# A change to a kernel

A Trainium2 kernel in raw Bass. Each change is traced through the code before it is run; then its result is given, and at the end why.

## The inputs

From the reference program:

~~~python
D_MODEL = 1024
BATCH = 1
SEQ = 1024
DEPTH = 1
DEC_BATCH = 1
DEC_SEQ = 64
PAST_LEN = 1024
CHUNK = 64
WINDOW = 128
WINDOW_CHUNKS = WINDOW // CHUNK
HEAD_DIM = 64
ATTN_HEADS = 8
KV_HEADS = 2
ATTN_GROUP = ATTN_HEADS // KV_HEADS
RET_HEADS = 8
RET_HEAD_DIM = 64
ATTN_WIDTH = ATTN_HEADS * HEAD_DIM
KV_WIDTH = KV_HEADS * HEAD_DIM
RET_WIDTH = RET_HEADS * RET_HEAD_DIM
MIX_WIDTH = ATTN_WIDTH + RET_WIDTH
IN_WIDTH = ATTN_WIDTH + 2 * KV_WIDTH + 4 * RET_WIDTH
PEER_HEADS = 8
PEER_KEYS = 128
PEER_EXPERTS = PEER_KEYS * PEER_KEYS
PEER_QDIM = 256
PEER_HALF = PEER_QDIM // 2
PEER_TOPK = 16
PEER_BLOCK = 128
EPS = 1e-6
NEG_INF = -1e30
kernel_name = "hymba_swa_retention_peer_stream_step"
_drawn_inputs = setup_inputs
def setup_inputs(seed: int = 0) -> dict:
    key = jax.random.key(seed)
    ks = jax.random.split(key, 18)
    f32 = jnp.float32
    nrm = lambda k, shape, scale: jax.random.normal(k, shape, f32) * scale
    return {
        "x_prompt": nrm(ks[0], (BATCH, SEQ, D_MODEL), 1.0),
        "x_sample": nrm(ks[1], (DEC_BATCH, DEC_SEQ, D_MODEL), 1.0),
        "cache_attn_k": nrm(ks[2], (DEPTH, DEC_BATCH, WINDOW, KV_HEADS, HEAD_DIM), 1.0),
        "cache_attn_v": nrm(ks[3], (DEPTH, DEC_BATCH, WINDOW, KV_HEADS, HEAD_DIM), 1.0),
        "state_ret": nrm(ks[4], (DEPTH, DEC_BATCH, RET_HEADS, RET_HEAD_DIM, RET_HEAD_DIM), 1.0),
        "attn_norm_g": 1.0 + nrm(ks[5], (DEPTH, D_MODEL), 0.01),
        "w_in": nrm(ks[6], (DEPTH, D_MODEL, IN_WIDTH), D_MODEL ** -0.5),
        "attn_sinks": nrm(ks[7], (DEPTH, ATTN_HEADS), 0.5),
        "ret_norm_g": 1.0 + nrm(ks[8], (DEPTH, RET_WIDTH), 0.01),
        "w_out": nrm(ks[9], (DEPTH, MIX_WIDTH, D_MODEL), MIX_WIDTH ** -0.5),
        "ffn_norm_g": 1.0 + nrm(ks[10], (DEPTH, D_MODEL), 0.01),
        "peer_w_q": nrm(ks[11], (DEPTH, D_MODEL, PEER_HEADS * PEER_QDIM), D_MODEL ** -0.5),
        "peer_sub_keys": nrm(ks[12], (DEPTH, PEER_HEADS, 2, PEER_KEYS, PEER_HALF), PEER_HALF ** -0.5),
        "peer_u": nrm(ks[13], (DEPTH, PEER_EXPERTS, D_MODEL), D_MODEL ** -0.5),
        "peer_v": nrm(ks[14], (DEPTH, PEER_EXPERTS, D_MODEL), 0.5),
        "final_norm_g": 1.0 + nrm(ks[15], (D_MODEL,), 0.01),
    }
def setup_inputs(seed=0):
    import zlib
    import numpy as np
    out = dict(_drawn_inputs(seed))
    spreads = {}
    factors = {'attn_sinks': 77.236, 'ret_norm_g': 55.908, 'final_norm_g': 187.697, 'ffn_norm_g': 20.294}
    for name, (base, spread) in spreads.items():
        noise = np.random.default_rng([zlib.crc32(name.encode()), seed]).standard_normal(out[name].shape)
        drawn = base * np.exp(spread * noise) if base else spread * noise
        out[name] = __import__('jax').numpy.asarray(drawn.astype(out[name].dtype))
    for name, factor in factors.items():
        out[name] = (out[name] * factor).astype(out[name].dtype)
    return out
~~~

## The kernel

This version passes the check below. Parts that the changes do not touch are left out, as marked.

~~~python
from contextlib import ExitStack
import numpy as np
import concourse.bass as bass
from concourse import mybir
ALU = mybir.AluOpType
ACT = mybir.ActivationFunctionType
F32 = mybir.dt.float32
I32 = mybir.dt.int32
U32 = mybir.dt.uint32
AX_X = mybir.AxisListType.X
P = 128
D = 1024
KC = D // P
CHUNK = 64
WINDOW = 128
HD = 64
HEADS = 8
KVH = 2
RH = 8
AW = HEADS * HD
KVW = KVH * HD
RW = RH * HD
IN_W = AW + 2 * KVW + 4 * RW
C_KA, C_VA = AW, AW + KVW
C_QR = AW + 2 * KVW
C_KR, C_VR, C_GT = C_QR + RW, C_QR + 2 * RW, C_QR + 3 * RW
PH = 8
NKEY = 128
TOPK = 16
HC = 2 * PH
EPS = 1e-6
SLOTS = PH * TOPK
PROMPT_BLOCKS = 8
NBLK = PROMPT_BLOCKS + 1
SAMPLE = PROMPT_BLOCKS
MASKED_DIST = 1e30 * 256
WCOLS = 256
N_IN, N_OUT, N_Q = IN_W // WCOLS, D // WCOLS, 2 * PH * 128 // WCOLS
PIECES = N_IN + N_OUT + N_Q
WRING = 3
EARLY = 8
EARLY_LOADS = EARLY + 2
UXBUF = 2
UBUF = 4
VBUF = 5
WORK = 6144
RING = 14
SLOPES = [2.0 ** (-8.0 * (h + 1) / HEADS) for h in range(HEADS)]
def rows(b):
    return CHUNK if b == SAMPLE else P
def u_slots(b):
    return SLOTS // 2 if b == SAMPLE else SLOTS
def u_before(b):
    return SLOTS * b
def v_before(b):
    return P * b
def v_token(b, i):
    groups = rows(b) // 32
    return 32 * (i % groups) + i // groups
PHASES = [
# ... lines 61 to 67 left out
def place(b):
    return 2 if b == 0 else next(blocks.index(b) for blocks, _ in PHASES if b in blocks)
def sharing(b):
    return [c for c in range(b + 1) if place(c) == place(b)]
QUAD = 4
PIECE = 16
LEAD = 8
def v_quads(b):
    return rows(b) // QUAD
def quads_before(b):
    return P * b // QUAD
def pieces_before(b):
    return P * b // PIECE
# ... lines 81 to 105 left out
def plan():
    prev, out = (None, None), []
    for _, segs in PHASES:
        items = []
        for seg in segs:
            items += seg_items(prev, seg)
            prev = seg
        out.append(items)
    out[-1].append(("final", prev[1], 0))
    return out
PLAN = plan()
def gather_order():
    order = {}
    for items in PLAN:
        for kind, b, k in items:
            if kind == "u":
                order["u", u_before(b) + k] = len(order)
            elif kind == "v":
                order["v", v_before(b) + k] = len(order)
    return order
class Pace:
    NORM, PIECE, ATTN, PEER = 6, 3.6, 55, 105
    SPARE = 6
# ... lines 129 to 141 left out
        for n, (kind, u, _) in enumerate(items):
# ... lines 143 to 147 left out
    def slot(self, step, n, part=0.0):
        at = self.base[step] + self.width[step] * (n - self.done.get(step, 0) + part)
        n = int(at / self.total * (self.slots - self.SPARE)) if self.slots else 0
        return max([n] + [end for start, end in self.floors if at >= start])
def shape_constants():
# ... lines 153 to 174 left out
    iota = np.tile(np.arange(TOPK), (P, 1))
# ... lines 176 to 178 left out
CONST_WIDTHS = [WINDOW + P, RH * P, RH // 2 * P, 2 * RH, RH, TOPK, P]
def hymba_peer_program(nc, x_prompt, x_sample, cache_attn_k, cache_attn_v, state_ret, attn_norm_g, w_in,
# ... lines 181 to 185 left out
    def w_piece(n):
        if n < N_IN:
            view, n = w_views[0], n
        elif n < N_IN + N_OUT:
            view, n = w_views[1], n - N_IN
        else:
            view, n = w_views[2], n - N_IN - N_OUT
        return view[:, :, n * WCOLS:(n + 1) * WCOLS]
    def x_rows(b):
        return x_sample[0] if b == SAMPLE else x_prompt[0, b * P:(b + 1) * P, :]
    def y_rows(b):
        return y_sample[0] if b == SAMPLE else y_prompt[0, b * P:(b + 1) * P, :]
    x1_dram = nc.dram_tensor("x1_scratch", (NBLK, P, D), F32).ap()
    with ExitStack() as ctx:
        def sb(name, shape, dt=F32):
            return ctx.enter_context(nc.sbuf_tensor(name, shape, dt))
        def sem(name):
            return ctx.enter_context(nc.semaphore(name))
# ... lines 204 to 216 left out
        wbuf = sb("wbuf", [P, WRING, KC, WCOLS])
        keysT = sb("keysT", [P, HC, NKEY])
        ring = sb("ring", [P, RING, D])
# ... lines 220 to 222 left out
        actT = sb("actT", [P, 2, KC, P])
        wide = sb("wide", [P, 2 * IN_W])
        early = ring[:, 2:5, :].rearrange("p r n -> p (r n)")
        x_of = {0: ring[:, 0, :]}
        act_of = {0: ring[:, 1, :].rearrange("p (k t) -> p k t", t=P)}
        proj_of, pq_of = {0: early[:, 0:IN_W]}, {0: early[:, 0:HC * P]}
        for blocks, _ in PHASES[1:]:
# ... lines 230 to 235 left out
        def part(n):
            off[0] += n
            assert off[0] <= WORK
            return work[:, off[0] - n:off[0]]
        KW = WINDOW + P
# ... lines 241 to 254 left out
        pqT = part(HC * P).rearrange("p (c t) -> p c t", t=P)
        sims = part(HC * NKEY).rearrange("p (c n) -> p c n", n=NKEY)
# ... lines 257 to 290 left out
        ps = ctx.enter_context(nc.psum_tensor("ps", [P, 8, 512], F32))
        B_UX, B_ACC = 4, 6
        ux_ps = ps[:, B_UX:B_UX + 2, :].rearrange("p a n -> p (a n)")
        consts_in = sem("consts_in")
        cache_in = sem("cache_in")
        keys_in = sem("keys_in")
        x_landed = [sem(f"x_landed{g}") for g in range(3)]
        w_landed = [sem(f"w_landed{i}") for i in range(WRING)]
        x1_stored = [sem(f"x1_stored{g}") for g in range(3)]
        sample_packed = sem("sample_packed")
        x1_in = sem("x1_in")
# ... lines 302 to 312 left out
        h_ready, h_tr, hT_ready = sem("h_ready"), sem("h_tr"), sem("hT_ready")
# ... lines 314 to 324 left out
        out_done, x1_ready = sem("out_done"), sem("x1_ready")
        sq2_ready, ms2_ready, sd2_ready = sem("sq2_ready"), sem("ms2_ready"), sem("sd2_ready")
        h2_ready, h2_tr, h2T_ready = sem("h2_ready"), sem("h2_tr"), sem("h2T_ready")
        q_done, q_ready = sem("q_done"), sem("q_ready")
        pq_tr, pqT_ready = sem("pq_tr"), sem("pqT_ready")
        sims_done, sims_ready = sem("sims_done"), sem("sims_ready")
# ... lines 331 to 333 left out
        expert_tr, expertT_ready = sem("expert_tr"), sem("expertT_ready")
# ... lines 335 to 342 left out
            def __init__(self, item):
                self.item = item
            def phase(self, n):
                blocks, _ = PHASES[n]
                self.pace, self.todo, self.at = Pace(blocks, PLAN[n]), PLAN[n], 0
            def upto(self, n):
                while self.at < min(n, len(self.todo)):
                    self.item(*self.todo[self.at])
                    self.at += 1
            def step(self, name, n, part=0.0):
                self.upto(self.pace.slot(name, n, part))
            def rest(self):
                self.upto(len(self.todo))
        class Chain:
            def __init__(self, eng, own):
                self.eng, self.own, self.count, self.last = eng, own, {}, None
            def put(self, ins, signal=None):
                signal = signal or self.own
                ins.then_inc(signal, 1)
                self.count[signal.name] = self.count.get(signal.name, 0) + 1
                self.last = (signal, self.count[signal.name])
            def settle(self):
                self.eng.wait_ge(*self.last)
        following = PHASES[1][0]
        early_h = {3: 0, 6: 1}
        order = gather_order()
        gathers = {n: kind for kind, n in order.items()}
        def await_tile(eng, kind, n):
            at = order[kind, n]
            eng.wait_ge(landed[at % RING], 16 * (at // RING + 1))
            return ring[:, at % RING, :]
        def nothing(*_):
            pass
        @block.sync
        def _(sp):
            def load_piece(blocks, n):
                b0, G = blocks[0], len(blocks)
                m = n - WRING
                if m < 0 and b0:
                    sp.wait_ge(q_done, N_Q * b0)
                elif 0 <= m < N_IN:
                    sp.wait_ge(in_done, N_IN * b0 + (m + 1) * G)
                elif N_IN <= m < N_IN + N_OUT:
                    sp.wait_ge(out_done, N_OUT * b0 + (m - N_IN + 1) * G)
                elif m >= 0:
                    sp.wait_ge(q_done, N_Q * b0 + (m - N_IN - N_OUT + 1) * G)
                sp.dma_start(wbuf[:, n % WRING], w_piece(n)).then_inc(w_landed[n % WRING], 16)
            def stream(blocks, ns):
                b0, G = blocks[0], len(blocks)
                for n in ns:
                    m = n - WRING
                    if m < 0:
                        load_piece(blocks, n)
                        continue
                    name, first = (("w_in", 0) if m < N_IN else ("w_out", N_IN) if m < N_IN + N_OUT
                                   else ("w_q", N_IN + N_OUT))
                    if m == N_IN:
                        for g, b in enumerate(blocks):
                            if b >= SAMPLE - 1:
                                th.step("attn", g, 1.0)
                                store_window_and_state(b)
                    if m == N_IN + N_OUT:
                        for g, b in enumerate(blocks):
                            th.step("norm2", g)
                            T = rows(b)
                            sp.wait_ge(x1_ready, N_OUT * b0 + (N_OUT - 1) * G + g + 1)
                            sp.dma_start(x1_dram[b, 0:T, :], x_of[b][0:T, :]).then_inc(x1_stored[place(b)], 16)
                    th.step(name, (m - first) * G + G - 1, 0.5)
                    load_piece(blocks, n)
            def load_x(b):
                g, users = place(b), sharing(b)
                if len(users) > 1:
                    sp.wait_ge(h2_ready, users[-2] + 1)
                    sp.wait_ge(x1_stored[g], 16 * (len(users) - 1))
                sp.dma_start(x_of[b][0:rows(b), :], x_rows(b)).then_inc(x_landed[g], 16)
            def store_window_and_state(b):
                T = rows(b)
# ... lines 420 to 434 left out
            for n_phase, (blocks, _) in enumerate(PHASES):
                th.phase(n_phase)
                th.upto(1)
                G = len(blocks)
# ... lines 439 to 442 left out
                if b0 == 0:
                    load_x(0)
                    sp.dma_start(const[:], tables).then_inc(consts_in, 16)
                    for t, src in ((g_attn, attn_norm_g[0]), (g_ffn, ffn_norm_g[0]), (g_ret, ret_norm_g[0]),
                                   (sinks, attn_sinks[0]), (g_fin, final_norm_g)):
                        sp.dma_start(t[:], src.partition_broadcast(P)).then_inc(consts_in, 16)
                    sp.dma_start(sims[:, :, :], peer_sub_keys[0].rearrange("h c n d -> n (h c) d")
                                 ).then_inc(keys_in, 16)
                    sp.dma_start(cache_k[:], cache_attn_k[0, 0].rearrange("t h d -> t (h d)")).then_inc(cache_in, 16)
                    sp.dma_start(cache_v[:], cache_attn_v[0, 0].rearrange("t h d -> t (h d)")).then_inc(cache_in, 16)
                    old = state_ret[0, 0].rearrange("(a e) d f -> e d a f", e=2)
                    for e in range(2):
                        half = slice(HD * e, HD * e + HD)
                        sp.dma_start(state_s[half, :, :], old[e]).then_inc(cache_in, 16)
                if b0 == 0:
                    stream(blocks, range(N_IN))
                    for b in following:
                        load_x(b)
                    stream(blocks, range(N_IN, PIECES))
                    stream(following, range(EARLY_LOADS))
                elif blocks == PHASES[1][0]:
                    stream(blocks, range(EARLY_LOADS, PIECES))
# ... lines 465 to 469 left out
                if blocks[-1] == SAMPLE:
                    th.step("peer", G - 1, 0.98)
                    sp.wait_ge(expert_ready, 2 * NBLK)
                    low, high = slice(0, 64), slice(64, 128)
                    for buf, i, cols in ((u_idx, SAMPLE % UBUF, high), (u_gate, SAMPLE % UBUF, high),
                                         (u_x, SAMPLE % UXBUF, slice(0, D))):
                        width = cols.stop - cols.start
                        sp.dma_start(buf[high, i, 0:width], buf[low, i, cols]).then_inc(sample_packed, 16)
                th.rest()
            sp.wait_ge(y_stored, 16 * NBLK)
            sp.wait_ge(side_stored, 16 * 10)
            for b in (0, PROMPT_BLOCKS - 1, SAMPLE):
                sp.wait_ge(x1_stored[place(b)], 16 * len(sharing(b)))
        @block.gpsimd
        def _(pool):
            pool.memset(spread[:], 0.0).then_inc(cleared, 1)
            pool.memset(weight[:], 0.0).then_inc(cleared, 1)
            pool.memset(state[:, :, :], 0.0).then_inc(cleared, 1)
            def gather(at, table, idx):
                if at >= RING:
                    kind, n = gathers[at - RING]
                    if kind == "u":
                        pool.wait_ge(dots_done, n + 1)
                    else:
                        pool.wait_ge(summed, n // QUAD + 1)
                pool.indirect_dma_start(ring[:, at % RING, :], None, table,
                                        bass.IndirectOffsetOnAxis(ap=idx, axis=0)).then_inc(landed[at % RING], 16)
            def item(kind, b, k):
                if kind == "u":
                    i, n = b % UBUF, u_before(b) + k
                    if b == 0 and k == 0:
                        pool.wait_ge(first_experts, 1)
                        pool.wait_ge(x1_stored[place(0)], 16)
                    if k == (SLOTS // 2 if b == 0 else 0):
                        pool.wait_ge(expert_ready, 2 * b + 1)
                        if b == SAMPLE:
                            pool.wait_ge(sample_packed, 48)
                    gather(order["u", n], u_table, u_idx[:, i, k:k + 1])
                elif kind == "v":
                    i, n, t = b % VBUF, v_before(b) + k, v_token(b, k)
                    if k == 0:
                        pool.wait_ge(expertT_ready, b + 1)
                    gather(order["v", n], v_table, v_idx[:, i, t:t + 1])
            th = Threader(item)
            for n_phase, (blocks, _) in enumerate(PHASES):
                th.phase(n_phase)
                th.rest()
        @block.scalar
        def _(act):
            ch = Chain(act, act_step)
            copy = nc.scalar.copy
            def item(kind, b, k):
                if kind == "v" and k == 0:
                    act.wait_ge(x1_stored[place(b)], 16 * len(sharing(b)))
                    if b:
                        act.wait_ge(y_stored, 16 * b)
# ... lines 526 to 564 left out
            def final(v):
                T = rows(v)
                act.wait_ge(fin_ms, v + 1)
                ch.put(nc.scalar.activation(fin_s[0:T, 2:3], fin_s[0:T, 1:2], ACT.Sqrt), fin_sd)
                act.wait_ge(y_ready, v + 1)
                act.dma_start(y_rows(v), x1_v[0:T, :]).then_inc(y_stored, 16)
            def square_sum(b, g, ms, sd, sq):
                T = rows(b)
                if ch.last:
                    ch.settle()
                ch.put(nc.scalar.activation(junk[0:T, :], x_of[b][0:T, :], ACT.Square,
                                            accum_out=norm_s[0:T, g:g + 1]), sq)
                act.wait_ge(ms, b + 1)
                ch.put(nc.scalar.activation(norm_s[0:T, 4 + g:5 + g], norm_s[0:T, 2 + g:3 + g], ACT.Sqrt), sd)
            def four(bank, T):
                return ps[:, bank, :].rearrange("p (c t) -> p c t", c=4)[:, :, 0:T]
            def squares_1(blocks):
                for g, b in enumerate(blocks):
                    th.step("norm1", g)
                    act.wait_ge(x_landed[place(b)], 16 * len(sharing(b)))
                    if b == 0:
                        act.wait_ge(cleared, 3)
                    square_sum(b, g, ms1_ready, sd1_ready, sq1_ready)
            def h_copied(g, b):
                T = rows(b)
                th.step("norm1", g, 0.5)
                for i in range(2):
                    act.wait_ge(h_tr, 2 * b + i + 1)
                    ch.put(copy(act_of[b][:, 4 * i:4 * i + 4, 0:T], four(i, T)), hT_ready)
            def projected(blocks, pieces):
                G = len(blocks)
                for p in pieces:
                    for g, b in enumerate(blocks):
                        m = p * G + g
                        th.step("w_in", m, 0.5)
                        act.wait_ge(in_done, N_IN * blocks[0] + m + 1)
                        T = rows(b)
                        dst, src = proj_of[b][0:T, p * WCOLS:(p + 1) * WCOLS], ps[0:T, 2 + m % 2, 0:WCOLS]
                        if p < KVH:
                            dst = proj_of[b][0:T, 0:AW].rearrange("p (j v d) -> p j v d", v=KVH, d=HD)[:, :, p, :]
                            src = src.rearrange("p (j d) -> p j d", d=HD)
                        ch.put(copy(dst, src), proj_ready)
            th = Threader(item)
            for n_phase, (blocks, _) in enumerate(PHASES):
                th.phase(n_phase)
                G = len(blocks)
# ... lines 611 to 627 left out
                for g, b in enumerate(blocks):
                    T = rows(b)
# ... lines 630 to 677 left out
                for g, b in enumerate(blocks):
                    th.step("norm2", g)
                    act.wait_ge(x1_ready, N_OUT * b0 + (N_OUT - 1) * G + g + 1)
                    square_sum(b, g, ms2_ready, sd2_ready, sq2_ready)
                for g, b in enumerate(blocks):
                    T = rows(b)
# ... lines 684 to 691 left out
                for p in range(N_Q):
                    for g, b in enumerate(blocks):
                        m = p * G + g
                        th.step("w_q", m, 0.5)
                        act.wait_ge(q_done, N_Q * b0 + m + 1)
                        ch.put(copy(pq_of[b][0:rows(b), p * WCOLS:(p + 1) * WCOLS],
                                    ps[0:rows(b), 2 + m % 2, 0:WCOLS]), q_ready)
                        if b == 0 and m in early_h:
                            h_copied(early_h[m], following[early_h[m]])
                for g, b in enumerate(blocks):
                    T = rows(b)
                    th.step("peer", g)
                    if b:
                        act.wait_ge(expert_ready, 2 * b)
                    for i in range(4):
                        act.wait_ge(pq_tr, 4 * b + i + 1)
                        ch.put(copy(pqT[:, 4 * i:4 * i + 4, 0:T], four(i, T)), pqT_ready)
                    for i in range(4):
                        act.wait_ge(sims_done, 4 * b + i + 1)
                        ch.put(copy(sims[0:T, 4 * i:4 * i + 4, :], four(i, P)[0:T]), sims_ready)
                    if b == 0:
                        projected(following, range(EARLY - 2))
                    th.step("peer", g, 0.85)
                    act.wait_ge(gdiff_ready, b + 1)
# ... lines 716 to 720 left out
        def _(dve):
            ch = Chain(dve, vec_step)
            v_ = nc.vector
            def item(kind, b, k):
                if kind == "u":
                    dot(b, k)
                elif kind == "weights":
                    weights(b)
                elif kind == "final":
                    final(b)
            def dot(u, k):
                n = u_before(u) + k
                if k == 0:
                    dve.wait_ge(ux_ready, u + 1)
                    if u:
                        dve.wait_ge(weight_ready, u)
                row = await_tile(dve, "u", n)
                ch.put(v_.tensor_tensor_reduce(out=row, in0=row, in1=ux_ps, scale=1.0, scalar=0.0,
                                               op0=ALU.mult, op1=ALU.add, accum_out=hidden[:, k:k + 1]), dots_done)
# ... lines 740 to 755 left out
            def final(v):
                T = rows(v)
# ... lines 758 to 772 left out
            def norm(b, g, sq, ms, sd, gain, out, out_sem):
                T = rows(b)
                dve.wait_ge(sq, b + 1)
                ch.put(v_.tensor_scalar(norm_s[0:T, 2 + g:3 + g], norm_s[0:T, g:g + 1], 1.0 / D, EPS,
                                        ALU.mult, ALU.add), ms)
                dve.wait_ge(sd, b + 1)
                ch.put(v_.reciprocal(norm_s[0:T, 6 + g:7 + g], norm_s[0:T, 4 + g:5 + g]))
                ch.settle()
                def last():
                    ch.put(v_.scalar_tensor_tensor(out=out[0:T, :], in0=x_of[b][0:T, :],
                                                   scalar=norm_s[0:T, 6 + g:7 + g], in1=gain[0:T, :],
                                                   op0=ALU.mult, op1=ALU.mult), out_sem)
                return last
            def norm_1(blocks):
                for g, b in enumerate(blocks):
                    th.step("norm1", g)
                    last = norm(b, g, sq1_ready, ms1_ready, sd1_ready, g_attn, h_nat, h_ready)
                    if b:
                        dve.wait_ge(h_tr, 2 * b)
                        dve.wait_ge(mix_tr, 2 * blocks[0])
                    last()
            def per_head(ap, T, n):
                return ap[0:T, :].unsqueeze(2).broadcast_to([T, HEADS, n])
            def top16(values, best, where, T, count, tick):
                for half in range(2):
                    out = slice(8 * half, 8 * half + 8)
                    ch.settle()
                    for c in range(count):
                        ch.put(v_.max(best[0:T, c, out], values[0:T, c, :]))
                        tick()
                    ch.settle()
                    for c in range(count):
                        ch.put(v_.max_index(where[0:T, c, out], best[0:T, c, out], values[0:T, c, :]))
                        tick()
                    if half == 0:
                        ch.settle()
                        for c in range(count):
                            ch.put(v_.match_replace(values[0:T, c, :], best[0:T, c, out], values[0:T, c, :], -3.0e38))
                            tick()
            th = Threader(item)
            dve.wait_ge(consts_in, 16 * 6)
            for n_phase, (blocks, _) in enumerate(PHASES):
                th.phase(n_phase)
                G = len(blocks)
# ... lines 817 to 822 left out
                for g, b in enumerate(blocks):
                    T = rows(b)
# ... lines 825 to 917 left out
                for p in range(N_OUT):
                    for g, b in enumerate(blocks):
                        m = p * G + g
                        th.step("w_out", m, 0.5)
                        T = rows(b)
                        dve.wait_ge(out_done, N_OUT * b0 + m + 1)
                        x = x_of[b][0:T, p * WCOLS:(p + 1) * WCOLS]
                        ch.put(v_.tensor_tensor(x, x, ps[0:T, 2 + m % 2, 0:WCOLS], ALU.add), x1_ready)
# ... lines 926 to 930 left out
                        dve.wait_ge(ux_ready, b - UXBUF + 1)
                    last()
                if b0 == 0:
                    norm_1(following)
                for g, b in enumerate(blocks):
                    T = rows(b)
                    th.step("peer", g, 0.1)
                    ticks = [0]
                    def tick():
                        ticks[0] += 1
                        if ticks[0] % 4 == 0:
                            th.step("peer", g, 0.1 + 0.6 * ticks[0] / (5 * (HC + PH)))
                    dve.wait_ge(sims_ready, 4 * b + 4)
                    if b >= UBUF:
                        dve.wait_ge(dots_done, u_before(b - UBUF) + u_slots(b - UBUF))
                        dve.wait_ge(weight_ready, b - UBUF + 1)
                    if b:
                        dve.wait_ge(expert_tr, b)
                    for h0, h1 in ((0, PH // 2), (PH // 2, PH)) if b == 0 else ((0, PH),):
                        H, c0, c1, e0, e1 = h1 - h0, 2 * h0, 2 * h1, TOPK * h0, TOPK * h1
                        top16(sims[:, c0:c1, :], top_v[:, c0:c1, :], top_i[:, c0:c1, :], T, 2 * H, tick)
                        ch.settle()
                        ch.put(v_.tensor_copy(top_f[0:T, c0:c1, :], top_i[0:T, c0:c1, :]))
                        pair = top_v[0:T, c0:c1, :].rearrange("p (h s) k -> p h s k", s=2)
# ... lines 955 to 1007 left out
        def _(pe):
            def item(kind, b, k):
                if kind == "v" and k % QUAD == QUAD - 1:
                    quad(b, k // QUAD)
                elif kind == "weights":
                    pe.wait_ge(weight_ready, b + 1)
                    pe.transpose(ps[:, B_UX, 0:P], weight[:], ident).then_inc(weight_tr, 1)
            def quad(v, q):
# ... lines 1016 to 1021 left out
                for c in range(2):
                    for i, (t, tile) in enumerate(zip(tokens, tiles)):
                        j = 32 * (t // 32)
                        at = 32 * ((QUAD * q + i) % (2 * PIECE)) + 31 - t % 32
                        mm = pe.matmul(ps[j:j + 32, B_ACC + c, :], spread[:, at:at + 32],
                                       tile[:, 512 * c:512 * c + 512], start=(t % 32 == 0),
                                       stop=(t % 32 == 31), skip_group_check=True)
                mm.then_inc(summed, 1)
            def transposed(bank, T, src, count, signal, width=P):
                for c in range(count):
                    mm = pe.transpose(ps[0:width, bank, c * P:c * P + T], src(c), ident[0:T, 0:T])
                mm.then_inc(signal, 1)
            def h_transposed(g, b, free, count):
                T = rows(b)
                th.step("norm1", g, 0.5)
                pe.wait_ge(h_ready, b + 1)
                if b:
                    pe.wait_ge(hT_ready, 2 * b)
                    pe.wait_ge(free, count)
                for i in range(2):
                    transposed(i, T, lambda c: h_nat[0:T, (4 * i + c) * P:(4 * i + c + 1) * P], 4, h_tr)
            def project(blocks, grp, pieces):
                G = len(blocks)
                for p in pieces:
                    for g, b in enumerate(blocks):
                        m = p * G + g
                        th.step("w_in", m)
                        pe.wait_ge(hT_ready, 2 * b + 2)
                        if m >= 2:
                            pe.wait_ge(proj_ready, N_IN * blocks[0] + m - 1)
                        product(grp, "w_in", 0, p, m, b, in_done)
            def product(grp, name, first, p, m, b, signal):
                n, T = first + p, rows(b)
                pe.wait_ge(w_landed[n % WRING], 16 * (grp * len(range(n % WRING, PIECES, WRING)) + n // WRING + 1))
                for k in range(KC):
                    if k == KC // 2:
                        th.step(name, m, 0.5)
                    mm = pe.matmul(ps[0:T, 2 + m % 2, 0:WCOLS], act_of[b][:, k, 0:T], wbuf[:, n % WRING, k, :],
                                   start=(k == 0), stop=(k == KC - 1))
                mm.then_inc(signal, 1)
            th = Threader(item)
            pe.wait_ge(consts_in, 16 * 6)
            grp = 0
            for n_phase, (blocks, _) in enumerate(PHASES):
                th.phase(n_phase)
                G = len(blocks)
# ... lines 1068 to 1086 left out
                for g, b in enumerate(blocks):
                    T = rows(b)
# ... lines 1089 to 1169 left out
                for p in range(N_OUT):
                    for g, b in enumerate(blocks):
# ... lines 1172 to 1174 left out
                        if m >= 2:
                            pe.wait_ge(x1_ready, N_OUT * b0 + m - 1)
                        product(grp, "w_out", N_IN, p, m, b, out_done)
                for g, b in enumerate(blocks):
                    T = rows(b)
# ... lines 1180 to 1182 left out
                    if g:
                        pe.wait_ge(h2T_ready, 2 * b)
                    for i in range(2):
                        transposed(i, T, lambda c: u_x[0:T, b % UXBUF, (4 * i + c) * P:(4 * i + c + 1) * P], 4, h2_tr)
                for p in range(N_Q):
                    for g, b in enumerate(blocks):
                        m = p * G + g
                        th.step("w_q", m)
                        pe.wait_ge(h2T_ready, 2 * b + 2)
                        if m < 2:
                            pe.wait_ge(x1_ready, N_OUT * (b0 + G))
                        else:
                            pe.wait_ge(q_ready, N_Q * b0 + m - 1)
                        product(grp, "w_q", N_IN + N_OUT, p, m, b, q_done)
                        if b == 0 and m in early_h:
                            h_transposed(early_h[m], following[early_h[m]], h2T_ready, 2)
                for g, b in enumerate(blocks):
                    T = rows(b)
                    th.step("peer", g)
                    pe.wait_ge(q_ready, N_Q * (b0 + G))
                    pe.wait_ge(h2T_ready, 2 * (b0 + G))
                    if b == 0:
                        pe.wait_ge(hT_ready, 2 * (following[-1] + 1))
                    if g:
                        pe.wait_ge(sims_ready, 4 * b)
                        pe.wait_ge(expertT_ready, b)
                    for i in range(4):
                        transposed(i, T, lambda c: pq_of[b][0:T, (4 * i + c) * P:(4 * i + c + 1) * P], 4, pq_tr)
                    pe.wait_ge(pqT_ready, 4 * b + 4)
                    for c in range(HC):
                        mm = pe.matmul(ps[0:T, c // 4, (c % 4) * P:(c % 4 + 1) * P], pqT[:, c, 0:T], keysT[:, c, :],
                                       start=True, stop=True)
                        if c % 4 == 3:
                            mm.then_inc(sims_done, 1)
                    if b == 0:
                        pe.wait_ge(sims_ready, 4)
                        project(following, grp + 1, range(EARLY))
                    th.step("peer", g, 0.95)
                    pe.wait_ge(expert_ready, 2 * b + 1)
# ... lines 1222 to 1224 left out
_INS = ["x_prompt", "x_sample", "cache_attn_k", "cache_attn_v", "state_ret", "attn_norm_g", "w_in", "attn_sinks",
        "ret_norm_g", "w_out", "ffn_norm_g", "peer_w_q", "peer_sub_keys", "peer_u", "peer_v", "final_norm_g"]
_OUTS = [(1, 1024, D), (1, CHUNK, D), (1, 1, WINDOW, KVH, HD), (1, 1, WINDOW, KVH, HD), (1, 1, RH, HD, HD),
         (1, 1, WINDOW, KVH, HD), (1, 1, WINDOW, KVH, HD), (1, 1, RH, HD, HD)]
def kernel(**inputs):
# ... lines 1230 to 1234 left out
    for name, a in feeds:
        arrays[f"in_{name}_dram"] = a
        args.append(nc.dram_tensor(f"in_{name}_dram", a.shape, mybir.dt.from_np(a.dtype), kind="ExternalInput").ap())
    for i, shape in enumerate(_OUTS):
        args.append(nc.dram_tensor(f"out_{i}_dram", shape, F32, kind="ExternalOutput").ap())
# ... lines 1240 to 1243 left out
~~~

## The check

Each version is built for the chip and then run in the instruction-level simulator with its race detector on. The run must end, and the outputs must be finite and agree with the reference within bounds. A version can fail by a data race, a semaphore race, a deadlock, NaN or inf, wrong values, a read of memory that it has not written, or a refusal by the build. The simulator fills memory that was never written with NaN and refuses most reads of bytes that still belong to an earlier tile.

## Change 1, to the kernel above

~~~diff
--- before.py
+++ after.py
@@ -38,6 +38,7 @@
 N_IN, N_OUT, N_Q = IN_W // WCOLS, D // WCOLS, 2 * PH * 128 // WCOLS
 PIECES = N_IN + N_OUT + N_Q
 WRING = 3
+WFIRST = 9
 EARLY = 8
 EARLY_LOADS = EARLY + 2
 UXBUF = 2
@@ -223,6 +224,9 @@
         actT = sb("actT", [P, 2, KC, P])
         wide = sb("wide", [P, 2 * IN_W])
         early = ring[:, 2:5, :].rearrange("p r n -> p (r n)")
+        wfirst = ([wbuf[:, i] for i in range(WRING)]
+                  + [wide[:, i * KC * WCOLS:(i + 1) * KC * WCOLS].rearrange("p (k n) -> p k n", k=KC) for i in range(2)]
+                  + [ring[:, i:i + 2, :].rearrange("p r (k n) -> p (r k) n", n=WCOLS) for i in (5, 7, 9, 11)])
         x_of = {0: ring[:, 0, :]}
         act_of = {0: ring[:, 1, :].rearrange("p (k t) -> p k t", t=P)}
         proj_of, pq_of = {0: early[:, 0:IN_W]}, {0: early[:, 0:HC * P]}
@@ -295,7 +299,7 @@
         cache_in = sem("cache_in")
         keys_in = sem("keys_in")
         x_landed = [sem(f"x_landed{g}") for g in range(3)]
-        w_landed = [sem(f"w_landed{i}") for i in range(WRING)]
+        w_landed = [sem(f"w_landed{i}") for i in range(WFIRST)]
         x1_stored = [sem(f"x1_stored{g}") for g in range(3)]
         sample_packed = sem("sample_packed")
         x1_in = sem("x1_in")
@@ -364,9 +368,15 @@
             def settle(self):
                 self.eng.wait_ge(*self.last)
         following = PHASES[1][0]
-        early_h = {3: 0, 6: 1}
+        assert len(following) == 2
         order = gather_order()
         gathers = {n: kind for kind, n in order.items()}
+        def w_place(grp, n):
+            if grp == 0:
+                return wfirst[n % WFIRST], w_landed[n % WFIRST], 16 * (n // WFIRST + 1)
+            i = n % WRING
+            before = len(range(i, PIECES, WFIRST)) + (grp - 1) * len(range(i, PIECES, WRING))
+            return wbuf[:, i], w_landed[i], 16 * (before + n // WRING + 1)
         def await_tile(eng, kind, n):
             at = order[kind, n]
             eng.wait_ge(landed[at % RING], 16 * (at // RING + 1))
@@ -377,7 +387,7 @@
         def _(sp):
             def load_piece(blocks, n):
                 b0, G = blocks[0], len(blocks)
-                m = n - WRING
+                m = n - (WRING if b0 else WFIRST)
                 if m < 0 and b0:
                     sp.wait_ge(q_done, N_Q * b0)
                 elif 0 <= m < N_IN:
@@ -386,7 +396,8 @@
                     sp.wait_ge(out_done, N_OUT * b0 + (m - N_IN + 1) * G)
                 elif m >= 0:
                     sp.wait_ge(q_done, N_Q * b0 + (m - N_IN - N_OUT + 1) * G)
-                sp.dma_start(wbuf[:, n % WRING], w_piece(n)).then_inc(w_landed[n % WRING], 16)
+                place_of, landed_at, _ = w_place(0 if b0 == 0 else 1, n)
+                sp.dma_start(place_of, w_piece(n)).then_inc(landed_at, 16)
             def stream(blocks, ns):
                 b0, G = blocks[0], len(blocks)
                 for n in ns:
@@ -455,10 +466,12 @@
                         half = slice(HD * e, HD * e + HD)
                         sp.dma_start(state_s[half, :, :], old[e]).then_inc(cache_in, 16)
                 if b0 == 0:
-                    stream(blocks, range(N_IN))
+                    for n in range(PIECES):
+                        load_piece(blocks, n)
                     for b in following:
                         load_x(b)
-                    stream(blocks, range(N_IN, PIECES))
+                    sp.wait_ge(x1_ready, N_OUT)
+                    sp.dma_start(x1_dram[0, :, :], x_of[0]).then_inc(x1_stored[place(0)], 16)
                     stream(following, range(EARLY_LOADS))
                 elif blocks == PHASES[1][0]:
                     stream(blocks, range(EARLY_LOADS, PIECES))
@@ -500,6 +513,7 @@
                     if b == 0 and k == 0:
                         pool.wait_ge(first_experts, 1)
                         pool.wait_ge(x1_stored[place(0)], 16)
+                        pool.wait_ge(pqT_ready, 4)
                     if k == (SLOTS // 2 if b == 0 else 0):
                         pool.wait_ge(expert_ready, 2 * b + 1)
                         if b == SAMPLE:
@@ -591,6 +605,16 @@
                 for i in range(2):
                     act.wait_ge(h_tr, 2 * b + i + 1)
                     ch.put(copy(act_of[b][:, 4 * i:4 * i + 4, 0:T], four(i, T)), hT_ready)
+            def q_bank(b, i):
+                return i % 2 if b == 0 else i
+            def pq_copied(b, first, T):
+                for i in (first, first + 1):
+                    act.wait_ge(pq_tr, 4 * b + i + 1)
+                    ch.put(copy(pqT[:, 4 * i:4 * i + 4, 0:T], four(q_bank(b, i), T)), pqT_ready)
+            def sims_copied(b, first, T):
+                for i in (first, first + 1):
+                    act.wait_ge(sims_done, 4 * b + i + 1)
+                    ch.put(copy(sims[0:T, 4 * i:4 * i + 4, :], four(q_bank(b, i), P)[0:T]), sims_ready)
             def projected(blocks, pieces):
                 G = len(blocks)
                 for p in pieces:
@@ -696,20 +720,24 @@
                         act.wait_ge(q_done, N_Q * b0 + m + 1)
                         ch.put(copy(pq_of[b][0:rows(b), p * WCOLS:(p + 1) * WCOLS],
                                     ps[0:rows(b), 2 + m % 2, 0:WCOLS]), q_ready)
-                        if b == 0 and m in early_h:
-                            h_copied(early_h[m], following[early_h[m]])
+                        if b == 0 and m in (3, 7):
+                            pq_copied(b, (m - 3) // 2, P)
+                        if b == 0 and m == 4:
+                            sims_copied(b, 0, P)
+                        if b == 0 and m == 5:
+                            h_copied(0, following[0])
                 for g, b in enumerate(blocks):
                     T = rows(b)
                     th.step("peer", g)
                     if b:
                         act.wait_ge(expert_ready, 2 * b)
-                    for i in range(4):
-                        act.wait_ge(pq_tr, 4 * b + i + 1)
-                        ch.put(copy(pqT[:, 4 * i:4 * i + 4, 0:T], four(i, T)), pqT_ready)
-                    for i in range(4):
-                        act.wait_ge(sims_done, 4 * b + i + 1)
-                        ch.put(copy(sims[0:T, 4 * i:4 * i + 4, :], four(i, P)[0:T]), sims_ready)
-                    if b == 0:
+                        for i in (0, 2):
+                            pq_copied(b, i, T)
+                        for i in (0, 2):
+                            sims_copied(b, i, T)
+                    else:
+                        sims_copied(b, 2, T)
+                        h_copied(1, following[1])
                         projected(following, range(EARLY - 2))
                     th.step("peer", g, 0.85)
                     act.wait_ge(gdiff_ready, b + 1)
@@ -783,8 +811,10 @@
                                                    scalar=norm_s[0:T, 6 + g:7 + g], in1=gain[0:T, :],
                                                    op0=ALU.mult, op1=ALU.mult), out_sem)
                 return last
-            def norm_1(blocks):
+            def norm_1(blocks, gs=None):
                 for g, b in enumerate(blocks):
+                    if gs is not None and g not in gs:
+                        continue
                     th.step("norm1", g)
                     last = norm(b, g, sq1_ready, ms1_ready, sd1_ready, g_attn, h_nat, h_ready)
                     if b:
@@ -931,7 +961,7 @@
                         dve.wait_ge(ux_ready, b - UXBUF + 1)
                     last()
                 if b0 == 0:
-                    norm_1(following)
+                    norm_1(following, (0,))
                 for g, b in enumerate(blocks):
                     T = rows(b)
                     th.step("peer", g, 0.1)
@@ -940,7 +970,7 @@
                         ticks[0] += 1
                         if ticks[0] % 4 == 0:
                             th.step("peer", g, 0.1 + 0.6 * ticks[0] / (5 * (HC + PH)))
-                    dve.wait_ge(sims_ready, 4 * b + 4)
+                    dve.wait_ge(sims_ready, 4 * b + 4 if b else 2)
                     if b >= UBUF:
                         dve.wait_ge(dots_done, u_before(b - UBUF) + u_slots(b - UBUF))
                         dve.wait_ge(weight_ready, b - UBUF + 1)
@@ -948,6 +978,9 @@
                         dve.wait_ge(expert_tr, b)
                     for h0, h1 in ((0, PH // 2), (PH // 2, PH)) if b == 0 else ((0, PH),):
                         H, c0, c1, e0, e1 = h1 - h0, 2 * h0, 2 * h1, TOPK * h0, TOPK * h1
+                        if b == 0 and h0:
+                            norm_1(following, (1,))
+                            dve.wait_ge(sims_ready, 4)
                         top16(sims[:, c0:c1, :], top_v[:, c0:c1, :], top_i[:, c0:c1, :], T, 2 * H, tick)
                         ch.settle()
                         ch.put(v_.tensor_copy(top_f[0:T, c0:c1, :], top_i[0:T, c0:c1, :]))
@@ -1040,6 +1073,19 @@
                     pe.wait_ge(free, count)
                 for i in range(2):
                     transposed(i, T, lambda c: h_nat[0:T, (4 * i + c) * P:(4 * i + c + 1) * P], 4, h_tr)
+            def q_bank(b, i):
+                return i % 2 if b == 0 else i
+            def pq_transposed(b, first, T):
+                pe.wait_ge(q_ready, N_Q * b + 2 * (first + 2) if b == 0 else N_Q * (b0 + G))
+                for i in (first, first + 1):
+                    transposed(q_bank(b, i), T, lambda c: pq_of[b][0:T, (4 * i + c) * P:(4 * i + c + 1) * P], 4, pq_tr)
+            def similar(b, first, T):
+                for i in (first, first + 1):
+                    pe.wait_ge(pqT_ready, 4 * b + (first + 2 if b == 0 else 4))
+                    for c in range(4 * i, 4 * i + 4):
+                        mm = pe.matmul(ps[0:T, q_bank(b, i), (c % 4) * P:(c % 4 + 1) * P], pqT[:, c, 0:T],
+                                       keysT[:, c, :], start=True, stop=True)
+                    mm.then_inc(sims_done, 1)
             def project(blocks, grp, pieces):
                 G = len(blocks)
                 for p in pieces:
@@ -1052,11 +1098,12 @@
                         product(grp, "w_in", 0, p, m, b, in_done)
             def product(grp, name, first, p, m, b, signal):
                 n, T = first + p, rows(b)
-                pe.wait_ge(w_landed[n % WRING], 16 * (grp * len(range(n % WRING, PIECES, WRING)) + n // WRING + 1))
+                w, landed_at, count = w_place(grp, n)
+                pe.wait_ge(landed_at, count)
                 for k in range(KC):
                     if k == KC // 2:
                         th.step(name, m, 0.5)
-                    mm = pe.matmul(ps[0:T, 2 + m % 2, 0:WCOLS], act_of[b][:, k, 0:T], wbuf[:, n % WRING, k, :],
+                    mm = pe.matmul(ps[0:T, 2 + m % 2, 0:WCOLS], act_of[b][:, k, 0:T], w[:, k, :],
                                    start=(k == 0), stop=(k == KC - 1))
                 mm.then_inc(signal, 1)
             th = Threader(item)
@@ -1194,28 +1241,32 @@
                         else:
                             pe.wait_ge(q_ready, N_Q * b0 + m - 1)
                         product(grp, "w_q", N_IN + N_OUT, p, m, b, q_done)
-                        if b == 0 and m in early_h:
-                            h_transposed(early_h[m], following[early_h[m]], h2T_ready, 2)
+                        if b == 0 and m == 3:
+                            pe.wait_ge(h2T_ready, 2)
+                            pq_transposed(b, 0, P)
+                        if b == 0 and m == 4:
+                            similar(b, 0, P)
+                        if b == 0 and m == 5:
+                            h_transposed(0, following[0], sims_ready, 2)
                 for g, b in enumerate(blocks):
                     T = rows(b)
                     th.step("peer", g)
-                    pe.wait_ge(q_ready, N_Q * (b0 + G))
-                    pe.wait_ge(h2T_ready, 2 * (b0 + G))
+                    if b:
+                        pe.wait_ge(h2T_ready, 2 * (b0 + G))
+                        pe.wait_ge(q_ready, N_Q * (b0 + G))
+                        if g:
+                            pe.wait_ge(sims_ready, 4 * b)
+                            pe.wait_ge(expertT_ready, b)
+                        for i in (0, 2):
+                            pq_transposed(b, i, T)
+                        for i in (0, 2):
+                            similar(b, i, T)
+                    else:
+                        pe.wait_ge(hT_ready, 2 * (following[0] + 1))
+                        pq_transposed(b, 2, T)
+                        similar(b, 2, T)
+                        h_transposed(1, following[1], sims_ready, 4)
                     if b == 0:
-                        pe.wait_ge(hT_ready, 2 * (following[-1] + 1))
-                    if g:
-                        pe.wait_ge(sims_ready, 4 * b)
-                        pe.wait_ge(expertT_ready, b)
-                    for i in range(4):
-                        transposed(i, T, lambda c: pq_of[b][0:T, (4 * i + c) * P:(4 * i + c + 1) * P], 4, pq_tr)
-                    pe.wait_ge(pqT_ready, 4 * b + 4)
-                    for c in range(HC):
-                        mm = pe.matmul(ps[0:T, c // 4, (c % 4) * P:(c % 4 + 1) * P], pqT[:, c, 0:T], keysT[:, c, :],
-                                       start=True, stop=True)
-                        if c % 4 == 3:
-                            mm.then_inc(sims_done, 1)
-                    if b == 0:
-                        pe.wait_ge(sims_ready, 4)
                         project(following, grp + 1, range(EARLY))
                     th.step("peer", g, 0.95)
                     pe.wait_ge(expert_ready, 2 * b + 1)
~~~

### Trace

1. Hunks in order.
   - Constants: `WFIRST = 9`.
   - `wfirst`: nine piece buffers, three from `wbuf`, two from `wide`, four from ring rows 5-12.
   - `w_landed` grows to nine semaphores.
   - `w_place` replaces inline slot and count arithmetic; `early_h` goes.
   - SP: `load_piece` uses distance 9 in phase 0; all 23 pieces load first, then x of the following blocks, then the x1 store.
   - Pool: adds `pqT_ready` >= 4 before the first gather.
   - ACT: adds `q_bank`, `pq_copied`, `sims_copied`; reorders copies in the block 0 q loop and peer part.
   - DVE: `norm_1(following)` splits into g=0 before the top16 and g=1 before its second half; the first wait becomes `sims_ready` >= 2.
   - PE: `pq_transposed` and `similar`; h transposes move to m=5 and after the second `similar`.

2. Sizes. IN_W = 512 + 256 + 2048 = 2816, so N_IN = 11, N_OUT = 4, N_Q = 8, PIECES = 23. A piece is 8*256 = 2048 floats. `wide` has 5632 columns, and two pieces use 4096. Two ring rows give 2048 floats, and rows 5..12 avoid x (0), act (1) and early (2-4). The rearrange of two whole adjacent rows is contiguous. No new SBUF is taken, and six more semaphores are few against the 256 on the core, of which some are reserved.

3. Do the landing counts agree? Phase 0 slot 0 takes pieces 0, 9, 18, giving 16, 32, 48. Slot 2 takes 2, 11, 20. Slot 8 takes 8, 17. In group 1, `before` for i=0 is len(range(0,23,9)) = 3, so piece 0 waits for 64 and piece 3 for 80. For i=2, group 2 adds len(range(2,23,3)) = 7, matching its seven loads per group. The counts agree.

4. Is a slot reloaded before its reader ends? n=9 has m=0 and waits `in_done` >= 1. n=19 has m=10 and waits `in_done` >= 11. n=20 has m=11 and waits `out_done` >= 1, which releases piece 11, the first w_out piece. n=22 waits `out_done` >= 3. The following n=0 waits `q_done` >= 8, after pieces 18-20 were used. These waits hold.

5. Can the ring gathers overwrite weights still in use? Gather 0 waits `x1_stored` >= 16 and `pqT_ready` >= 4. The fourth pqT copy waits `pq_tr` 4, and PE's second `pq_transposed` waits `q_ready` >= 8, so all eight q products are over, as are the reads of act and pq. The added Pool wait protects rows 1-12. `projected(following)` writing projections follows `in_done` of later PE work, which also comes after those products. The aliases of lines 230-235 are left out.

6. Does loading the following x later starve anyone? It now sits behind `out_done` >= 3. SP's path up to there needs only block 0's input, mixing and output products. Whether ACT asks for x earlier depends on where it calls `squares_1(following)`, so that call's position is examined next.

7. The ACT call is in omitted lines, but its position is bounded. In the passing version the ACT q loop runs `h_copied(1, following[1])` at m=6, which waits `h_tr` >= 6 for block 2. PE's `h_transposed` waits `h_ready` >= 3. DVE's `norm` for b=2 waits `sq1_ready` >= 3 first. The increment of `sq1_ready` comes from `square_sum` on ACT. ACT's q loop is printed whole and has no such call. Therefore `squares_1(following)` for blocks 1 and 2 stands before ACT's q loop. No hunk of the change touches that region.

8. `square_sum` also waits: after the Square it does `act.wait_ge(ms, b + 1)`, then Sqrt. For b=2 that is `ms1_ready` >= 3. Only DVE's `norm` increments `ms1_ready`, once per block, in order 0, 1, 2. It also means the call could not come before ACT's attention or norm2 work in the passing version, since DVE's `norm_1(following)` is after its norm2. So step 6 closes: x arrives by then, as x1 already needs all four output products.

9. Where does DVE now produce the third `ms1_ready`? Before the peer part it runs `norm_1(following, (0,))`: with gs=(0,), g=1 meets `continue`. `ms1_ready` reaches 2. DVE then executes `dve.wait_ge(sims_ready, 4 * b + 4 if b else 2)`, that is `sims_ready` >= 2. The b=2 norm comes only in `if b == 0 and h0: norm_1(following, (1,))`, after the whole first half of top16 and its expert work.

10. Who raises `sims_ready` to 2? Only ACT, in `sims_copied(b, 0, P)` at m=4 of its q loop. ACT reaches that loop only after `squares_1(following)`, which for b=2 is blocked on `ms1_ready` >= 3. Hence:
   - ACT holds at `ms1_ready` >= 3, with value 2.
   - DVE holds at `sims_ready` >= 2, with value 0.
   Each engine's stream is in order, so neither later instruction can run ahead.

11. Could another engine break it? PE issues q products m=0 and 1; at m=2 it waits `q_ready` >= 1, which ACT's q loop would give. PE stops as well. Pool waits `first_experts`; SP waits `q_done` >= 8 for the following pieces. Threaded items cannot supply either semaphore in the printed code: DVE's `dot` belongs to gathers not started, and the norm is not an item. Parts of ACT's item are left out, but the passing m=6 argument still places a `square_sum` of block 2, with its `ms` wait, ahead of the first sims copy.

12. The remaining new PE work, briefly. For block 0, banks 0 and 1 hold pq transposes, then sims. `similar(0,0)` waits `pqT_ready` 1 then 2, so bank 0 and bank 1 have been copied before being overwritten. `h_transposed(0)` waits `sims_ready` >= 2, and the second pq pair waits `hT_ready` >= 4. The last h waits `sims_ready` >= 4. Bank reuse is covered, had execution reached it.

13. Weighing: slots, counts and ring reuse hold in the printed lines. The wait cycle between ACT's second following-block square sum and DVE's postponed norm does not depend on timing, and occurs in phase 0 before the q projections drain. Hidden aliases could add a race, but nothing printed shows one. The forecast is that the run stops with ACT, DVE and PE all waiting.

Verdict before the run: it deadlocks (chance of passing: 5 in 100).

### Result

The version deadlocked.

~~~text
DeadlockException: Deadlock detected!
simulate(): machine quiescent with 17 timeline(s) still parked — deadlock:
  core 0 I-10533: parked on SemWait { wait: SyncWait { sync_type: semaphore, id: 185, ant_name: Some("sims_ready"), wait_mode: sem_ge_imm, wait_value: Some(2), wait_reg: None }, receive_overhead_ns: 11 }
  core 0 I-106: parked on SemWait { wait: SyncWait { sync_type: semaphore, id: 180, ant_name: Some("q_done"), wait_mode: sem_ge_imm, wait_value: Some(8), wait_reg: None }, receive_overhead_ns: 0 }
  core 0 I-15442: parked on SemWait { wait: SyncWait { sync_type: semaphore, id: 181, ant_name: Some("q_ready"), wait_mode: sem_ge_imm, wait_value: Some(1), wait_reg: None }, receive_overhead_ns: 12 }
  core 0 I-355: parked on SemWait { wait: SyncWait { sync_type: semaphore, id: 188, ant_name: Some("first_experts"), wait_mode: sem_ge_imm, wait_value: Some(1), wait_reg: None }, receive_overhead_ns: 8 }
  core 0 I-9163: parked on SemWait { wait: SyncWait { sync_type: semaphore, id: 144, ant_name: Some("ms1_ready"), wait_mode: sem_ge_imm, wait_value: Some(3), wait_reg: None }, receive_overhead_ns: 8 }
[cut]
~~~

## Trying a fix

Steps 7 to 10 found this fault. The message parks one wait at `ms1_ready` 3, ACT's for block 2, and another at `sims_ready` 2, DVE's; `q_ready` 1 and `q_done` 8 follow from them. Block 2's statistics must precede top16; only its `h_nat` write may stay late.

~~~diff
--- before.py
+++ after.py
@@ -812,4 +812,5 @@
                                                    op0=ALU.mult, op1=ALU.mult), out_sem)
                 return last
+            held = {}
             def norm_1(blocks, gs=None):
                 for g, b in enumerate(blocks):
@@ -817,5 +818,5 @@
                         continue
                     th.step("norm1", g)
-                    last = norm(b, g, sq1_ready, ms1_ready, sd1_ready, g_attn, h_nat, h_ready)
+                    last = held.pop(b, None) or norm(b, g, sq1_ready, ms1_ready, sd1_ready, g_attn, h_nat, h_ready)
                     if b:
                         dve.wait_ge(h_tr, 2 * b)
@@ -963,4 +964,5 @@
                 if b0 == 0:
                     norm_1(following, (0,))
+                    held[following[1]] = norm(following[1], 1, sq1_ready, ms1_ready, sd1_ready, g_attn, h_nat, h_ready)
                 for g, b in enumerate(blocks):
                     T = rows(b)
~~~

DVE now raises `ms1_ready` to 3 before it waits for `sims_ready`, so ACT reaches its q loop. The held step writes `h_nat` later, after `h_tr` 4, when PE has read block 1. Counts stay the same and the scalar in `norm_s` column 7 is settled. The risk is an overlap in left-out lines: DVE's first half now runs while PE still reads `pqT`, and `wide` holds early weights. The printed waits otherwise agree. Chance of passing: 77 in 100.

The patched version passed the check.

The pass confirms that raising `ms1_ready` to 3 before the wait for `sims_ready` 2 ends the cycle, and the overlaps feared in the forecast raised no race; no chip ran the patched version. The patch cures the fault. It gives up one part of the change: block 2's statistics return ahead of the first half of top16, while the `h_nat` write stays late. No other printed place needs mending.

## Why change 1 failed

The rule that decides the case is that each engine runs its stream in order, so an increment that stands behind a wait cannot come until that wait is met; where each of two engines waits for an increment that stands behind the other's wait, neither comes. Before the change, DVE ran `norm_1(following)` whole ahead of its wait for `sims_ready`, which kept both halves of the exchange with ACT in step. A chip would hang too (not run): the hang guide in the Trainium skill lists unsatisfiable semaphore waits as a cause.

The trace in hindsight. The forecast was right, and by the real cause; steps 7 to 10 decided it. Step 12 has one detail to correct: "`similar(0,0)` waits `pqT_ready` 1 then 2". The code gives `4 * b + (first + 2 if b == 0 else 4)`, which is 2 on both trips; the bank reuse stays covered. The place of the ACT call rested on left-out lines, inferred from the passing `h_copied` at m = 6; the parked `ms1_ready` >= 3 supports it. For the simulator, the pass of the patched version also settles the landing counts, the ring reuse and the aliases left open in step 5. The runs showed no second fault.

To carry over. When part of a multi-engine exchange is postponed on one engine, list the semaphores that the moved code raises partway, not only its final output, and check whether the partner engine waits for them before the work that the new position depends on.
